# A change to a kernel

A Trainium2 kernel in Tile. Each change is traced through the code before it is run; then its result is given, and at the end why.

## The inputs

From the reference program:

~~~python
D_MODEL = 1024
BATCH = 1
SEQ = 256
DEPTH = 1
A_HEADS = 8
A_HEAD_DIM = 64
A_WIDTH = A_HEADS * A_HEAD_DIM
MOBA_BLOCK = 256
MOBA_TOPK = 3
MOBA_Q_CHUNK = 32
B_HEADS = 8
B_NOPE = 64
B_ROPE = 32
B_V = 64
B_WIDTH = B_HEADS * B_V
Q_LORA = 256
KV_LORA = 128
MLA_Q_BLOCK = 128
PEER_HEADS = 8
PEER_NKEYS = 128
PEER_EXPERTS = PEER_NKEYS * PEER_NKEYS
PEER_HALF = 128
PEER_QDIM = 2 * PEER_HALF
PEER_TOPK = 16
PEER_TOKEN_CHUNK = 128
ROPE_THETA = 10000.0
RMS_EPS = 1e-6
IN_WIDTHS = (A_WIDTH, A_WIDTH, A_WIDTH, Q_LORA, KV_LORA, B_ROPE, D_MODEL, D_MODEL)
IN_TOTAL = 3 * A_WIDTH + Q_LORA + KV_LORA + B_ROPE + 2 * D_MODEL
kernel_name = "hybrid_moba_mla_peer_block"
_drawn_inputs = setup_inputs
def setup_inputs(seed: int = 0) -> dict:
    key = jax.random.key(seed)
    ks = jax.random.split(key, 20)
    f32 = jnp.float32
    L = DEPTH
    def nrm(k, shape, scale):
        return jax.random.normal(k, shape, f32) * scale
    def gain(k, shape):
        return 1.0 + 0.02 * jax.random.normal(k, shape, f32)
    x = jax.random.normal(ks[0], (BATCH, SEQ, D_MODEL), f32)
    positions = jnp.broadcast_to(jnp.arange(SEQ, dtype=jnp.int32), (BATCH, SEQ))
    return {
        "x": x,
        "positions": positions,
        "mix_norm_g": gain(ks[1], (L, D_MODEL)),
        "w_in": nrm(ks[2], (L, D_MODEL, IN_TOTAL), D_MODEL ** -0.5),
        "q_norm_g": gain(ks[3], (L, Q_LORA)),
        "w_q_up": nrm(ks[4], (L, Q_LORA, B_HEADS * (B_NOPE + B_ROPE)), Q_LORA ** -0.5),
        "kv_norm_g": gain(ks[5], (L, KV_LORA)),
        "w_kv_up": nrm(ks[6], (L, KV_LORA, B_HEADS * (B_NOPE + B_V)), KV_LORA ** -0.5),
        "w_branch_a": nrm(ks[7], (L, A_WIDTH, D_MODEL), A_WIDTH ** -0.5),
        "w_branch_b": nrm(ks[8], (L, B_WIDTH, D_MODEL), B_WIDTH ** -0.5),
        "w_out": nrm(ks[9], (L, D_MODEL, D_MODEL), D_MODEL ** -0.5),
        "ffn_norm_g": gain(ks[10], (L, D_MODEL)),
        "w_peer_query": nrm(ks[11], (L, D_MODEL, PEER_HEADS * PEER_QDIM), D_MODEL ** -0.5),
        "peer_sub_keys_1": nrm(ks[12], (L, PEER_HEADS, PEER_NKEYS, PEER_HALF), PEER_HALF ** -0.5),
        "peer_sub_keys_2": nrm(ks[13], (L, PEER_HEADS, PEER_NKEYS, PEER_HALF), PEER_HALF ** -0.5),
        "peer_expert_u": nrm(ks[14], (L, PEER_EXPERTS, D_MODEL), D_MODEL ** -0.5),
        "peer_expert_v": nrm(ks[15], (L, PEER_EXPERTS, D_MODEL), (PEER_HEADS * PEER_TOPK) ** -0.5),
        "final_norm_g": gain(ks[16], (D_MODEL,)),
    }
def setup_inputs(seed=0):
    import zlib
    import numpy as np
    out = dict(_drawn_inputs(seed))
    spreads = {}
    factors = {'mix_norm_g': 8.0,
     'q_norm_g': 8.0,
     'kv_norm_g': 8.0,
     'ffn_norm_g': 45.906,
     'final_norm_g': 8.203}
    for name, (base, spread) in spreads.items():
        noise = np.random.default_rng([zlib.crc32(name.encode()), seed]).standard_normal(out[name].shape)
        drawn = base * np.exp(spread * noise) if base else spread * noise
        out[name] = __import__('jax').numpy.asarray(drawn.astype(out[name].dtype))
    for name, factor in factors.items():
        out[name] = (out[name] * factor).astype(out[name].dtype)
    return out
~~~

## The kernel

This version passes the check below.

~~~python
import math
from contextlib import ExitStack
import ml_dtypes
import numpy as np
import concourse.bass as bass
import concourse.tile as tile
from concourse import mybir
from concourse._compat import with_exitstack
F32 = mybir.dt.float32
F32R = mybir.dt.float32r
BF = mybir.dt.bfloat16
U32 = mybir.dt.uint32
I32 = mybir.dt.int32
AF = mybir.ActivationFunctionType
OP = mybir.AluOpType
AX = mybir.AxisListType
P = 128
T = 256
NT = 2
D = 1024
ND = 8
H = 8
EPS = 1e-6
NEG = -1.0e30
NA = 7
NCAND = 16 + 8 * NA + 8
CHUNKS = (416, 512, 512, 512, 512, 512, 512, 512)
SCALE_A = 1.0 / math.sqrt(64)
SCALE_B = 1.0 / math.sqrt(96)
NZ = 8
NB = 2
NP = 10
C_ID, C_FREQ, C_W = 0, 128, 176
B_ID, B_MASK, B_I16, B_IOTA, B_W = 0, 128, 384, 640, 1664
@with_exitstack
def block_kernel(ctx, tc, consts, constb, pos, x, g_mix, g_ffn, g_fin, w_in, g_q, w_qup, g_kv, w_kvup,
                 w_ba, w_bb, w_out, w_pq, keys, exp_u, exp_v, out):
    nc = tc.nc
    V, S, G, PE = nc.vector, nc.scalar, nc.gpsimd, nc.tensor
    ctx.enter_context(tc.manual_schedule())
    per = ctx.enter_context(tc.tile_pool(name="per", bufs=1))
    wp = ctx.enter_context(tc.tile_pool(name="wp", bufs=4))
    ps = ctx.enter_context(tc.tile_pool(name="ps", bufs=1, space=bass.MemoryType.PSUM))
    dram = ctx.enter_context(tc.tile_pool(name="dram", bufs=1, space=bass.MemoryType.DRAM))
    def acc():
        return ps.tile([P, 512], F32, name="acc", tag="acc", bufs=4)
    def sct():
        return ps.tile([P, 512], F32, name="sc", tag="sc", bufs=2)
    def trt():
        return ps.tile([P, 512], F32, name="tr", tag="tr", bufs=2)
    units = []
    def add(ap, w):
        units.append((ap, w))
        return len(units) - 1
    def flat_units(t, off, n, w):
        return [add(t[:, off + u * w: off + (u + 1) * w], w) for u in range(n)]
    def chunk_units(c):
        return flat_units(w_in, sum(CHUNKS[:c]) * 8, 4, 2 * CHUNKS[c])
    U_C = {c: chunk_units(c) for c in range(3)}
    U_QUP = flat_units(w_qup, 0, 2, 768)
    U_KVUP = flat_units(w_kvup, 0, 1, 1024)
    for c in range(3, 8):
        U_C[c] = chunk_units(c)
    U_BA = [flat_units(w_ba, 2048 * hf, 2, 1024) for hf in range(2)]
    U_BB = [flat_units(w_bb, 2048 * hf, 2, 1024) for hf in range(2)]
    U_OUT = {}
    for dq in range(2):
        for hf in range(2):
            for u in range(2):
                k = 4 * hf + 2 * dq + u
                U_OUT[hf, 2 * dq + u] = add(w_out[:, 1024 * k:1024 * (k + 1)], 1024)
    U_Q, U_U, U_V = {}, {}, {}
    def add_q(h):
        for c in range(2 * h, 2 * h + 2):
            units.append((w_pq[c * P:(c + 1) * P, :], 1024))
            U_Q[c] = len(units) - 1
    def add_u(j):
        units.append((exp_u[j], 1024))
        U_U[j] = len(units) - 1
    for h in range(H):
        add_q(h)
    for j in range(P):
        add_u(j)
    for j in range(P):
        units.append((exp_v[:, j, :], 1024))
        U_V[j] = len(units) - 1
    lo_eng = {i: True for c in range(4, 8) for i in U_C[c]}
    lo_eng.update({i: True for hf in range(2) for i in U_BA[hf]})
    lo_eng.update({U_Q[i]: True for i in range(16)})
    lo_eng.update({U_U[j]: True for j in range(NP)})
    raw, split = {}, {}
    state = {"dma": 0, "split": 0, "end": len(units)}
    def emit_dma():
        i = state["dma"]
        if i >= state["end"]:
            return
        ap, w = units[i]
        raw[i] = wp.tile([P, 1024], F32, name="raw")
        nc.sync.dma_start(raw[i][:, :w], ap)
        state["dma"] += 1
    def emit_split(later=None):
        i = state["split"]
        if i >= state["end"]:
            return
        while state["dma"] <= min(i + 3, state["end"] - 1):
            emit_dma()
        ap, w = units[i]
        r = raw.pop(i)
        hi = wp.tile([P, 1024], F32R, name="hi")
        lo = wp.tile([P, 1024], F32R, name="lo")
        S.activation(hi[:, :w], r[:, :w], AF.Copy)
        e = G if lo_eng.get(i) else V
        def lower():
            e.tensor_tensor(lo[:, :w], r[:, :w], hi[:, :w].bitcast(F32), op=OP.subtract)
        if later is None:
            lower()
        else:
            later.append(lower)
        split[i] = (hi, lo)
        state["split"] += 1
    def wget(i, ahead=2):
        while state["split"] <= min(i + ahead, state["end"] - 1):
            emit_split()
        return split.pop(i)
    def mm3(o, sh, sl, mh, ml, start, stop):
        PE.matmul(o, sh, mh, start=start, stop=False)
        PE.matmul(o, sh, ml, start=False, stop=False)
        PE.matmul(o, sl, mh, start=False, stop=stop)
    ident = per.tile([P, P], F32, name="ident")
    c16 = per.tile([P, B_IOTA - B_I16], BF, name="c16")
    i16b = c16.rearrange("p (a k) -> p a k", a=16)
    iota = per.tile([P, P, NB], BF, name="iota")
    small = per.tile([P, 64], F32, name="small")
    nc.gpsimd.memset(small[:, 63:64], -0.5)
    h2 = per.tile([P, ND, 2, T], F32R, name="h2")
    h2h, h2l = h2[:, :, 0], h2[:, :, 1]
    x2d = dram.tile([T, D], F32, name="x2d")
    gd = dram.tile([P * P * P, 1], F32, name="gd")
    gld = dram.tile([P, P, P], F32, name="gld")
    p1 = ExitStack()
    pb = p1.enter_context(tc.tile_pool(name="pb", bufs=1))
    def n4(name):
        return pb.tile([P, 1024], F32, name=name, tag="n4", bufs=8)
    def t8(name):
        return pb.tile([P, 8, T], F32R, name=name, tag="t8", bufs=4)
    zero = pb.tile([P, 512], F32, name="zero")
    nc.gpsimd.memset(zero, 0.0)
    ones = pb.tile([P, P], F32, name="ones")
    nc.gpsimd.memset(ones, 1.0)
    xt = [n4("x0"), n4("x1")]
    gr, g0 = n4("gr"), n4("g0")
    V.memset(gr, 0.0)
    nc.scalar.dma_start(g0[0:1, :], g_mix)
    nc.scalar.dma_start(ident, consts[:, C_ID:C_ID + P])
    freq = pb.tile([P, 48], F32, name="freq")
    nc.scalar.dma_start(freq, consts[:, C_FREQ:C_FREQ + 48])
    for hf in range(2):
        cs = slice(hf * 512, (hf + 1) * 512)
        for t in range(NT):
            nc.sync.dma_start(xt[t][:, cs], x[t * P:(t + 1) * P, cs])
            if hf == 0:
                emit_dma()
    for _ in range(2):
        emit_dma()
    zb = zero.bitcast(BF)
    def idle(n):
        o = sct()
        for _ in range(n):
            PE.matmul(o, zb[:, :P], zb[:, :512], start=True, stop=True)
    idle(5)
    gbp = [acc(), acc()]
    def spread(hf):
        cs = slice(hf * 512, (hf + 1) * 512)
        PE.matmul(gbp[hf], ones, gr[:, cs], start=True, stop=True)
    V.tensor_copy(gr[0:1, :512], g0[0:1, :512])
    V.tensor_copy(gr[0:1, 512:], g0[0:1, 512:])
    spread(0)
    idle(2)
    posi = pb.tile([P, 16], I32, name="posi")[:, :NT]
    nc.gpsimd.dma_start(posi, pos)
    gqb = pb.tile([P, 384], F32, name="gqb")
    cb = pb.tile([P, B_I16], BF, name="cb")
    identb = cb[:, B_ID:B_ID + P]
    maskb = cb[:, B_MASK:B_MASK + 2 * P]
    def late_constants():
        nc.gpsimd.dma_start(c16, constb[:, B_I16:B_IOTA])
        nc.gpsimd.dma_start(cb, constb[:, :B_I16])
    tok = small[:, 44:45]
    tokw = pb.tile([P, P], F32, name="tokw")
    zq = [0]
    def clear_gates():
        if zq[0] < NZ:
            w = P * P // NZ
            dst = gd[zq[0] * P * w:(zq[0] + 1) * P * w, :].rearrange("(p a c) o -> p a (c o)", p=P, c=512)
            nc.scalar.dma_start(dst, zero[:, None, :].to_broadcast([P, w // 512, 512]))
            zq[0] += 1
    def rsqrt_mean(ss, n):
        G.tensor_scalar(ss, ss, 1.0 / n, EPS, op0=OP.mult, op1=OP.add)
        G.tensor_tensor(ss, ss, small[:, 63:64], op=OP.pow)
    def quad_T(src, dh, dl, t, b0, nb=4, scale=None, ps_=trt, diag=None):
        tr = ps_()
        for b in range(nb):
            bs = slice(b * P, (b + 1) * P)
            if diag is None:
                PE.transpose(tr[:, bs], src[:, bs], ident)
            else:
                PE.matmul(tr[:, bs], src[:, bs], diag, start=True, stop=True)
        tv = tr[:, :nb * P].rearrange("p (b n) -> p b n", b=nb)
        dst = (slice(None), slice(b0, b0 + nb), slice(t * P, (t + 1) * P))
        if scale is None:
            S.activation(dh[dst], tv, AF.Copy)
            V.tensor_tensor(dl[dst], tv, dh[dst].bitcast(F32), op=OP.subtract)
        else:
            S.activation(dh[dst], tv, AF.Copy, scale=scale)
            V.scalar_tensor_tensor(dl[dst], tv, scale, dh[dst].bitcast(F32), op0=OP.mult, op1=OP.subtract)
    hTh, hTl = t8("hTh"), t8("hTl")
    xg = [n4("xg") for _ in range(NT)]
    def gain_mul(t, hf):
        cs = slice(hf * 512, (hf + 1) * 512)
        V.tensor_tensor(xg[t][:, cs], xt[t][:, cs], gbp[hf], op=OP.mult)
    def x_T(t, hf):
        quad_T(xg[t][:, hf * 512:(hf + 1) * 512], hTh, hTl, t, 4 * hf)
    rs1 = [small[:, t:t + 1] for t in range(NT)]
    def row_scales():
        for t in range(NT):
            junk = n4("junk")
            S.activation(junk, xt[t], AF.Square, accum_out=rs1[t])
            rsqrt_mean(rs1[t], D)
    nstep = [0]
    def step(ids, u, nd, w, th, tl, tiles, before=None, ahead=2):
        nstep[0] += 1
        if nstep[0] > 4 and nstep[0] % 4 == 0:
            clear_gates()
        hi, lo = wget(ids[u], ahead)
        for low in range(2):
            for t in range(NT):
                if before and not low:
                    before(t)
                sl = slice(t * P, (t + 1) * P)
                o = tiles[t][:, :w]
                for k in range(2):
                    db, ws = 2 * u + k, slice(k * w, (k + 1) * w)
                    if low:
                        PE.matmul(o, th[:, db, sl], lo[:, ws], start=False, stop=db == nd - 1)
                    else:
                        PE.matmul(o, th[:, db, sl], hi[:, ws], start=db == 0, stop=False)
                        PE.matmul(o, tl[:, db, sl], hi[:, ws], start=False, stop=False)
    def chunk(c, between=()):
        tiles = [acc(), acc()]
        for u in range(4):
            step(U_C[c], u, ND, CHUNKS[c], hTh, hTl, tiles)
            if u < len(between):
                between[u]()
        return tiles
    def first_chunk():
        tiles = [acc(), acc()]
        gain_mul(0, 0)
        gain_mul(1, 0)
        later = []
        emit_split(later)
        x_T(0, 0)
        x_T(1, 0)
        spread(1)
        later.pop()()
        gain_mul(0, 1)
        emit_split()
        gain_mul(1, 1)
        step(U_C[0], 0, ND, CHUNKS[0], hTh, hTl, tiles, ahead=1)
        step(U_C[0], 1, ND, CHUNKS[0], hTh, hTl, tiles, ahead=0, before=lambda t: t and x_T(0, 1))
        emit_split()
        x_T(1, 1)
        step(U_C[0], 2, ND, CHUNKS[0], hTh, hTl, tiles, ahead=1)
        nc.sync.dma_start(gqb[:, :256], g_q.to_broadcast([P, 256]))
        nc.sync.dma_start(gqb[:, 256:], g_kv.to_broadcast([P, 128]))
        step(U_C[0], 3, ND, CHUNKS[0], hTh, hTl, tiles)
        row_scales()
        late_constants()
        emit_split()
        return tiles
    def rope(dst, src, cs, sn, nh, half):
        tc_ = pb.tile([P, 512], F32, name="rc", tag="rc", bufs=2)
        ts_ = pb.tile([P, 512], F32, name="rs", tag="rs", bufs=2)
        w = nh * 2 * half
        sh = [P, nh, 2, half]
        s4 = src.rearrange("p h (z f) -> p h z f", z=2)
        V.tensor_tensor(tc_[:, :w].rearrange("p (h z f) -> p h z f", h=nh, z=2), s4,
                        cs[:, None, None, :].to_broadcast(sh), op=OP.mult)
        V.tensor_tensor(ts_[:, :w].rearrange("p (h z f) -> p h z f", h=nh, z=2), s4,
                        sn[:, None, None, :].to_broadcast(sh), op=OP.mult)
        c3 = tc_[:, :w].rearrange("p (h z) -> p h z", h=nh)
        s3 = ts_[:, :w].rearrange("p (h z) -> p h z", h=nh)
        G.tensor_tensor(dst[:, :, :half], c3[:, :, :half], s3[:, :, half:], op=OP.subtract)
        G.tensor_tensor(dst[:, :, half:], c3[:, :, half:], s3[:, :, :half], op=OP.add)
    posf = pb.tile([P, 32], F32, name="posf")[:, :NT]
    G.tensor_copy(posf, posi)
    ang = pb.tile([P, NT, 48], F32, name="ang")
    kk = pb.tile([P, NT, 48], F32, name="kk")
    kc = pb.tile([P, NT, 48], F32, name="kc")
    arg = pb.tile([P, 2, NT, 48], F32, name="arg")
    trig = pb.tile([P, 2, NT, 48], F32, name="trig")
    trs = pb.tile([P, 2, NT, 32], F32, name="trs")
    def token_numbers():
        V.scalar_tensor_tensor(tokw.rearrange("p (a k) -> p a k", a=8), i16b[:, :8], 16.0,
                               i16b.rearrange("p k a -> p a k")[:, :8], op0=OP.mult, op1=OP.add)
        V.tensor_copy(iota, tokw[:, :, None].to_broadcast([P, P, NB]))
        V.tensor_tensor(tokw, ident, tokw, op=OP.mult)
        V.tensor_reduce(tok, tokw, AX.X, OP.add)
    def angles():
        for t in range(NT):
            G.tensor_scalar(ang[:, t], freq, posf[:, t:t + 1], None, op0=OP.mult)
        MAGIC = 1.5 * 2.0 ** 23
        C1 = 6.28125
        C2 = float(np.float32(np.round((2 * math.pi - C1) * 2 ** 20) / 2 ** 20))
        C3 = 2 * math.pi - C1 - C2
        for w in range(2):
            G.tensor_scalar(kk, ang, 1.0 / (2 * math.pi), 0.25 if w == 0 else 0.0, op0=OP.mult, op1=OP.add)
            G.tensor_scalar(kk, kk, MAGIC, None, op0=OP.add)
            G.tensor_scalar(kk, kk, MAGIC, None, op0=OP.subtract)
            a = arg[:, w]
            for c, prev in ((C1, ang), (C2, a), (C3, a)):
                G.tensor_scalar(kc, kk, -c, None, op0=OP.mult)
                G.tensor_tensor(a, kc, prev, op=OP.add)
            if w == 0:
                G.tensor_scalar(a, a, math.pi / 2, None, op0=OP.add)
            G.tensor_scalar(a, a, 3.1415925, -3.1415925, op0=OP.min, op1=OP.max)
    def sines():
        S.activation(trig, arg, AF.Sin)
        for t in range(NT):
            V.tensor_scalar(trs[:, :, t], trig[:, :, t, :32], rs1[t], None, op0=OP.mult)
    angles()
    lat = first_chunk()
    sines()
    cTh = pb.tile([P, 3, T], F32R, name="cTh")
    cTl = pb.tile([P, 3, T], F32R, name="cTl")
    kpe = pb.tile([P, NT, 32], F32, name="kpe")
    cn = [n4("cn"), n4("cn")]
    def latent_sums(t):
        c = cn[t]
        S.activation(c[:, :416], lat[t][:, :416], AF.Copy, scale=rs1[t])
        for k, (a, b) in enumerate(((0, 256), (256, 384))):
            ss = small[:, 4 + 2 * t + k:5 + 2 * t + k]
            S.activation(c[:, 512 + a:512 + b], c[:, a:b], AF.Square, accum_out=ss)
            rsqrt_mean(ss, b - a)
    def latent_norm(t):
        c = cn[t]
        for k, (a, b) in enumerate(((0, 256), (256, 384))):
            ss = small[:, 4 + 2 * t + k:5 + 2 * t + k]
            V.scalar_tensor_tensor(c[:, 512 + a:512 + b], c[:, a:b], ss, gqb[:, a:b], op0=OP.mult, op1=OP.mult)
        rope(kpe[:, t:t + 1, :], c[:, None, 384:416], trig[:, 0, t, 32:48], trig[:, 1, t, 32:48], 1, 16)
    for t in range(NT):
        latent_sums(t)
    qk_n = [n4("qk"), n4("qk")]
    qaT = pb.tile([P, 4, T], F32, name="qaT", tag="t4", bufs=4)
    kaT = pb.tile([P, 4, T], F32, name="kaT", tag="t4", bufs=4)
    def qa_evac(tiles, which):
        for t in range(NT):
            rope(qk_n[t][:, which * 512:(which + 1) * 512].rearrange("p (h z) -> p h z", h=H),
                 tiles[t].rearrange("p (h z) -> p h z", h=H), trs[:, 0, t], trs[:, 1, t], H, 32)
    def qa_T(which, dst):
        for t in range(NT):
            tr = trt()
            for b in range(4):
                PE.transpose(tr[:, b * P:(b + 1) * P],
                             qk_n[t][:, which * 512 + b * P:which * 512 + (b + 1) * P], ident)
            S.activation(dst[:, :, t * P:(t + 1) * P], tr.rearrange("p (b n) -> p b n", b=4), AF.Copy)
    qps = chunk(1, (lambda: latent_norm(0), lambda: latent_norm(1)))
    qa_evac(qps, 0)
    for t in range(NT):
        quad_T(cn[t][:, 512:], cTh, cTl, t, 0, nb=3)
    kps = chunk(2, (token_numbers,))
    qa_evac(kps, 1)
    qa_T(0, qaT)
    qb_n = [n4("qb"), n4("qb")]
    kb_n = [n4("kb"), n4("kb")]
    vb = [pb.tile([P, 512], F32, name="vb", tag="v", bufs=4) for _ in range(NT)]
    va = [pb.tile([P, 512], F32, name="va", tag="v", bufs=4) for _ in range(NT)]
    for hf in range(2):
        tiles = [acc(), acc()]
        hi, lo = wget(U_QUP[hf])
        for t in range(NT):
            sl = slice(t * P, (t + 1) * P)
            for b in range(2):
                bs = slice(b * 384, (b + 1) * 384)
                mm3(tiles[t][:, :384], cTh[:, b, sl], cTl[:, b, sl], hi[:, bs], lo[:, bs], b == 0, b == 1)
        for t in range(NT):
            src = tiles[t][:, :384].rearrange("p (h z) -> p h z", h=4)
            dst = qb_n[t][:, hf * 384:(hf + 1) * 384].rearrange("p (h z) -> p h z", h=4)
            S.activation(dst[:, :, :64], src[:, :, :64], AF.Copy)
            rope(dst[:, :, 64:], src[:, :, 64:], trig[:, 0, t, 32:48], trig[:, 1, t, 32:48], 4, 16)
    hi, lo = wget(U_KVUP[0])
    for hf in range(2):
        for t in range(NT):
            sl = slice(t * P, (t + 1) * P)
            kd = kb_n[t][:, :768].rearrange("p (h z) -> p h z", h=H)
            ku = acc()
            cs = slice(hf * 512, (hf + 1) * 512)
            mm3(ku, cTh[:, 2, sl], cTl[:, 2, sl], hi[:, cs], lo[:, cs], True, True)
            kv = ku.rearrange("p (h z) -> p h z", h=4)
            S.activation(kd[:, 4 * hf:4 * hf + 4, :64], kv[:, :, :64], AF.Copy)
            V.tensor_copy(vb[t][:, hf * 256:(hf + 1) * 256].rearrange("p (h z) -> p h z", h=4), kv[:, :, 64:])
            if hf == 0:
                G.tensor_copy(kd[:, :, 64:], kpe[:, t:t + 1, :].to_broadcast([P, H, 32]))
    vps = chunk(3)
    qa_T(1, kaT)
    for t in range(NT):
        S.activation(va[t], vps[t], AF.Copy, scale=rs1[t])
    qbT = t8("qbT")
    kbT = t8("kbT")
    def mla_T(src, dst, t, hf):
        tr = acc()
        for b in range(4):
            h = 4 * hf + b
            PE.transpose(tr[:96, b * P:(b + 1) * P], src[t][:, h * 96:(h + 1) * 96], ident)
        V.tensor_copy(dst.bitcast(F32)[:96, 4 * hf:4 * hf + 4, t * P:(t + 1) * P],
                      tr[:96].rearrange("p (b n) -> p b n", b=4))
    mla_steps = [(s, d, t, hf) for s, d in ((qb_n, qbT), (kb_n, kbT)) for t in range(NT) for hf in range(2)]
    ya = pb.tile([P, NT, 512], F32, name="ya", tag="y", bufs=2)
    yb = pb.tile([P, NT, 512], F32, name="yb", tag="y", bufs=2)
    heads = []
    for h in range(H):
        r = slice((h % 2) * 64, (h % 2) * 64 + 64)
        heads.append((qaT[r, h // 2, :], kaT[r, h // 2, :], va, h, SCALE_A, ya))
    for h in range(H):
        heads.append((qbT.bitcast(F32)[:96, h, :], kbT.bitcast(F32)[:96, h, :], vb, h, SCALE_B, yb))
    live = {}
    def att_a(i):
        q, k, v, h, sc, y = heads[i]
        s = sct()
        PE.matmul(s[:, :256], q[:, 128:], k, start=True, stop=False, skip_group_check=True)
        PE.matmul(s[:, 256:384], q[:, :128], k[:, :128], start=False, stop=False, skip_group_check=True)
        PE.matmul(s[:, 128:384], identb, maskb, start=False, stop=True, skip_group_check=True)
        st = pb.tile([P, 16], F32, name="st", tag="st", bufs=4)
        V.tensor_reduce(st[:, 0:1], s[:, 256:384], AX.X, OP.max)
        V.tensor_reduce(st[:, 1:2], s[:, :256], AX.X, OP.max)
        V.tensor_scalar(st[:, 2:4], st[:, 0:2], -sc, None, op0=OP.mult)
        p = pb.tile([P, 384], F32, name="p", tag="p", bufs=2)
        S.activation(p[:, :128], s[:, 256:384], AF.Exp, bias=st[:, 2:3], scale=sc, accum_out=st[:, 4:5])
        S.activation(p[:, 128:], s[:, :256], AF.Exp, bias=st[:, 3:4], scale=sc, accum_out=st[:, 5:6])
        live[i] = (p, st)
    def att_b(i):
        p, st = live[i]
        tr = trt()
        for b in range(3):
            PE.transpose(tr[:, b * P:(b + 1) * P], p[:, b * P:(b + 1) * P], ident)
        pt = pb.tile([P, 384], F32, name="pt", tag="pt", bufs=2)
        V.tensor_copy(pt, tr[:, :384])
        live[i] = (pt, st, tr)
    def att_c(i):
        q, k, v, h, sc, y = heads[i]
        pt, st, tr = live.pop(i)
        hs = slice(h * 64, (h + 1) * 64)
        PE.matmul(tr[:, 384:448], pt[:, :128], v[0][:, hs], start=True, stop=True)
        PE.matmul(tr[:, 448:512], pt[:, 128:256], v[0][:, hs], start=True, stop=False)
        PE.matmul(tr[:, 448:512], pt[:, 256:384], v[1][:, hs], start=False, stop=True)
        V.reciprocal(st[:, 6:8], st[:, 4:6])
        V.tensor_tensor(y[:, :, hs], tr[:, 384:512].rearrange("p (t z) -> p t z", t=2),
                        st[:, 6:8, None].to_broadcast([P, 2, 64]), op=OP.mult)
    tg = [[pb.tile([P, 1024], F32, name=f"tg{g}{t}") for t in range(NT)] for g in range(2)]
    rsh = small[:, 12:14]
    V.tensor_scalar(rsh, small[:, 0:2], 0.5, None, op0=OP.mult)
    yT = {}
    def y_T(y, g, t):
        if t == 0:
            yT[g] = [pb.tile([P, 4, T], F32R, name=f"yT{g}{k}", tag="t4", bufs=4) for k in range(2)]
        quad_T(y[:, t], yT[g][0], yT[g][1], t, 0, ps_=acc)
    def gate_gen(c):
        tiles = [acc(), acc()]
        for u in range(4):
            step(U_C[4 + c], u, ND, 512, hTh, hTl, tiles)
            if u == 3:
                for t in range(NT):
                    S.activation(tg[c // 2][t][:, (c % 2) * 512:(c % 2 + 1) * 512], tiles[t], AF.Tanh,
                                 scale=rsh[:, t:t + 1])
            yield
    def branch_gen(g, hf):
        tiles = [acc(), acc()]
        cs = slice(hf * 512, (hf + 1) * 512)
        for u in range(2):
            step((U_BA, U_BB)[g][hf], u, 4, 512, yT[g][0], yT[g][1], tiles)
            if u == 1:
                for t in range(NT):
                    V.scalar_tensor_tensor(tg[g][t][:, cs], tg[g][t][:, cs], 1.0, tiles[t], op0=OP.add, op1=OP.mult)
                    if g == 1:
                        V.tensor_tensor(tg[1][t][:, cs], tg[1][t][:, cs], tg[0][t][:, cs], op=OP.add)
            yield
    def fillers():
        for c in range(4):
            yield from gate_gen(c)
        for hf in range(2):
            yield from branch_gen(0, hf)
    fill = fillers()
    def filler():
        next(fill, None)
    NHD = 2 * H
    for i in range(NHD + 2):
        if i < NHD:
            att_a(i)
        if i < 8:
            mla_T(*mla_steps[i])
        filler()
        if 0 < i <= NHD:
            att_b(i - 1)
        if i > 1:
            att_c(i - 2)
        if i in (11, 12):
            y_T(ya, 0, i - 11)
    filler()
    for t in range(NT):
        y_T(yb, 1, t)
    filler()
    filler()
    mTh, mTl = t8("mTh"), t8("mTl")
    def merge_T(hf):
        for t in range(NT):
            quad_T(tg[1][t][:, hf * 512:(hf + 1) * 512], mTh, mTl, t, 4 * hf, scale=0.5)
    for _ in branch_gen(1, 0):
        pass
    bb1 = branch_gen(1, 1)
    next(bb1)
    merge_T(0)
    for _ in bb1:
        pass
    gb = n4("gb")
    nc.gpsimd.dma_start(gb, g_ffn.to_broadcast([P, D]))
    wo = [[acc(), acc()], [acc(), acc()]]
    for hf in range(2):
        for u in range(2):
            step({k: U_OUT[hf, k] for k in range(4)}, u, ND, 512, mTh, mTl, wo[hf])
            if (hf, u) == (0, 0):
                merge_T(1)
    x2 = [n4("x2") for _ in range(NT)]
    hg = [n4("hg") for _ in range(NT)]
    ss2 = small[:, 32:38]
    dg = [gqb[:, t * P:(t + 1) * P] for t in range(NT)]
    def residual(t, a, b, k, last_part=None):
        cs = slice(a, b)
        if last_part is None:
            V.tensor_tensor(x2[t][:, cs], wo[a // 512][t][:, a % 512:a % 512 + b - a], xt[t][:, cs], op=OP.add)
        else:
            V.tensor_tensor(x2[t][:, cs], x2[t][:, cs], last_part[:, :b - a], op=OP.add)
        S.activation(tg[0][t][:, cs], x2[t][:, cs], AF.Square, accum_out=ss2[:, 2 * k + t:2 * k + t + 1])
    def h2_gain(t, a, b):
        V.tensor_tensor(hg[t][:, a:b], x2[t][:, a:b], gb[:, a:b], op=OP.mult)
    def h2_T(t, hf, ps_=trt):
        quad_T(hg[t][:, hf * 512:(hf + 1) * 512], h2h, h2l, t, 4 * hf, ps_=ps_, diag=dg[t])
    wl = {(hf, u): wget(U_OUT[hf, 2 + u], 0) for hf in range(2) for u in range(2)}
    def out_mm(t, a, b, own=None):
        sl = slice(t * P, (t + 1) * P)
        hf, c0 = divmod(a, 512)
        for k in range(4):
            hi, lo = wl[hf, k // 2]
            cs = slice((k % 2) * 512 + c0, (k % 2) * 512 + c0 + b - a)
            o = wo[hf][t][:, c0:c0 + b - a] if own is None else own[:, :b - a]
            mm3(o, mTh[:, 4 + k, sl], mTl[:, 4 + k, sl], hi[:, cs], lo[:, cs], own is not None and k == 0, k == 3)
    def sq_sum(t, k, last=False):
        ss = ss2[:, t:t + 1]
        if k == 0:
            V.tensor_scalar(ss, ss, 1.0 / D, EPS, op0=OP.mult, op1=OP.add)
        else:
            V.scalar_tensor_tensor(ss, ss2[:, 2 * k + t:2 * k + t + 1], 1.0 / D, ss, op0=OP.mult, op1=OP.add)
        if last:
            G.tensor_tensor(ss, ss, small[:, 63:64], op=OP.pow)
            S.activation(dg[t], ident, AF.Copy, scale=ss)
    for hf in range(2):
        out_mm(0, 512 * hf, 512 * hf + 512)
        residual(0, 512 * hf, 512 * hf + 512, hf)
        h2_gain(0, 512 * hf, 512 * hf + 512)
        sq_sum(0, hf, hf == 1)
    lower = []
    emit_split(lower)
    out_mm(1, 0, 512)
    residual(1, 0, 512, 0)
    h2_gain(1, 0, 512)
    out_mm(1, 512, 768)
    residual(1, 512, 768, 1)
    V.tensor_tensor(x2[1][:, 768:], wo[1][1][:, 256:], xt[1][:, 768:], op=OP.add)
    sq_sum(1, 0)
    h2_gain(1, 512, 768)
    sq_sum(1, 1)
    own = sct()
    out_mm(1, 768, 1024, own)
    residual(1, 768, 1024, 2, own)
    h2_gain(1, 768, 1024)
    sq_sum(1, 2, True)
    lower.pop()()
    h2_T(0, 0, acc)
    h2_T(0, 1)
    idle(2)
    h2_T(1, 0)
    h2_T(1, 1, acc)
    for t in range(NT):
        nc.sync.dma_start(x2d[t * P:(t + 1) * P, :], x2[t])
    p1.close()
    mp = ctx.enter_context(tc.tile_pool(name="mp", bufs=1))
    gm = mp.tile([P, P, T], F32, name="gm")
    at = [0]
    def temp(cols):
        a = at[0]
        n = -(-cols // T)
        at[0] = a + n
        return gm[:, P - a - n:P - a, :].rearrange("p a b -> p (a b)")[:, :cols]
    HG = H // 2
    BT = [(t, g) for t in range(NT) for g in range(2)]
    def chk(ap):
        return ap.rearrange("p (c h k) -> p c h k", c=2, h=HG)
    kt = temp(2 * H * P).rearrange("p (c n) -> p c n", n=P)
    nc.sync.dma_start(kt, keys)
    mval = {b: chk(temp(P)) for b in BT}
    midx = {b: chk(temp(P).bitcast(U32)) for b in BT}
    cand = {b: temp(HG * NCAND).rearrange("p (h c) -> p h c", h=HG) for b in BT}
    bpos = {b: temp(HG * 16).bitcast(U32).rearrange("p (h k) -> p h k", h=HG) for b in BT}
    best = {b: temp(64).rearrange("p (h k) -> p h k", h=HG) for b in BT}
    dec = temp(6 * 64).rearrange("p (c k) -> p c k", c=6)
    oh = temp(1024).bitcast(BF).rearrange("p (h a k) -> p h a k", h=H, a=16)
    ix = temp(P).bitcast(BF).rearrange("p (h z) -> p h z", z=2)
    ab = temp(64).bitcast(BF).rearrange("p (c h k) -> p c h k", c=2, h=HG)
    rep = [temp(P) for _ in range(2)]
    ij = temp(P).rearrange("p (c k) -> p c k", c=2)
    sel = temp(3 * P).rearrange("p (c k) -> p c k", c=3)
    gate = [mp.tile([P, 64], F32, name=f"gate{g}") for g in range(2)]
    addr = [mp.tile([P, 64], U32, name=f"addr{g}") for g in range(2)]
    ijT = mp.tile([P, 2, P], BF, name="ijT")
    gTh = mp.tile([P, P], F32R, name="gTh")
    gTl = mp.tile([P, P], F32, name="gTl")
    gsum = small[:, 48:52]
    T0, T1 = slice(0, P), slice(P, T)
    held = []
    gp = ctx.enter_context(tc.tile_pool(name="gp", bufs=4))
    def spill():
        while held:
            k, g = held.pop()
            nc.sync.dma_start(gld[k], g)
    def gelu_in(j, so, keep=False):
        S.activation(gm[:, j, T0], so[:, T0], AF.Gelu)
        gl = gp.tile([P, P], F32, name="gs", bufs=3)
        S.activation(gl, so[:, T1], AF.Gelu)
        if keep:
            V.tensor_tensor(gm[:, j, T1], gm[:, j, T1], gl, op=OP.mult)
        else:
            spill()
            held.append((j, gl))
    def u_mm(j):
        hi, lo = wget(U_U[j])
        s = sct()
        so = s[:, :T]
        for b in range(ND):
            bs = slice(b * P, (b + 1) * P)
            PE.matmul(so, hi[:, bs], h2h[:, b, :], start=b == 0, stop=False)
            PE.matmul(so, hi[:, bs], h2l[:, b, :], start=False, stop=False)
            PE.matmul(so, lo[:, bs], h2h[:, b, :], start=False, stop=b == ND - 1)
        return so
    def u_narrow(j, keep=False):
        gelu_in(j, u_mm(j), keep)
    def u_wide(j):
        hi, lo = wget(U_U[j])
        s = trt() if j & 2 else sct()
        for b in range(ND):
            PE.matmul(s, hi[:, b * P:(b + 1) * P], h2[:, b].rearrange("p z n -> p (z n)"), start=b == 0, stop=False)
        for b in range(ND):
            PE.matmul(s[:, :T], lo[:, b * P:(b + 1) * P], h2h[:, b, :], start=False, stop=b == ND - 1)
        return s
    def u_sum(s):
        u = gp.tile([P, T], F32, name="us", tag="us", bufs=3)
        S.activation(u, s[:, T:], AF.Copy)
        V.tensor_tensor(u, u, s[:, :T], op=OP.add)
        return u
    pend = []
    def u_block(j, keep=False, between=None):
        u = u_sum(pend[0][1]) if pend else None
        if between:
            between()
        new = j, u_wide(j)
        if pend:
            gelu_in(pend.pop()[0], u, keep)
        pend.append(new)
    def u_end(keep=False):
        j, s = pend.pop()
        gelu_in(j, u_sum(s), keep)
    qs = {}
    p2 = ExitStack()
    qp = p2.enter_context(tc.tile_pool(name="qp", bufs=1))
    def query(n):
        hi, lo = wget(U_Q[n])
        q = sct()
        for k, (w, m) in enumerate(((hi, h2h), (hi, h2l), (lo, h2h))):
            for b in range(ND):
                PE.matmul(q[:, :T], w[:, b * P:(b + 1) * P], m[:, b, :], start=k == 0 and b == 0, stop=k == 2 and b == ND - 1)
        qs[n] = qp.tile([P, T], F32, name="qt", bufs=4)
        S.activation(qs[n], q[:, :T], AF.Copy)
    def scores(n):
        s = acc()[:, :T].rearrange("p (t n) -> p t n", t=NT)
        qt = qs.pop(n)
        for t in range(NT):
            PE.matmul(s[:, t, :], qt[:, t * P:(t + 1) * P], kt[:, n, :], start=True, stop=True)
        g, r = divmod(n // 2, HG)
        top16([(mval[t, g][:, n % 2, r, :], midx[t, g][:, n % 2, r, :], s[:, t, :], rep[t]) for t in range(NT)])
    def top16(jobs):
        n = range(len(jobs))
        for val, idx, src, r in jobs:
            V.max(val[:, 0:8], src)
        for val, idx, src, r in jobs:
            V.match_replace(r, val[:, 0:8], src, -3.0e38)
        for val, idx, src, r in jobs:
            V.max_index(idx[:, 0:8], val[:, 0:8], src)
        for val, idx, src, r in jobs:
            V.max(val[:, 8:16], r)
        for val, idx, src, r in jobs:
            V.max_index(idx[:, 8:16], val[:, 8:16], r)
    def candidates(b):
        m, c = mval[b], cand[b]
        V.tensor_tensor(c[:, :, 0:16], m[:, 0, :, 0:1].to_broadcast([P, HG, 16]), m[:, 1], op=OP.add)
        V.tensor_tensor(c[:, :, 16:16 + 8 * NA].rearrange("p h (a b) -> p h a b", a=NA),
                        m[:, 0, :, 1:1 + NA, None].to_broadcast([P, HG, NA, 8]),
                        m[:, 1, :, None, 0:8].to_broadcast([P, HG, NA, 8]), op=OP.add)
        V.tensor_tensor(c[:, :, 16 + 8 * NA:], m[:, 0, :, 1 + NA:16],
                        m[:, 1, :, 0:1].to_broadcast([P, HG, 8]), op=OP.add)
    def retrieve_top(b, h):
        c, pos = cand[b], bpos[b]
        top16([(best[b][:, h + k, :], pos[:, h + k, :], c[:, h + k, :], rep[k][:, :NCAND]) for k in range(2)])
    def gates(b):
        t, g = b
        return sel[:, 2, g * 64:(g + 1) * 64] if t else gate[g]
    def gate_in(b):
        V.tensor_tensor(gates(b).rearrange("p (h k) -> p h k", h=HG), best[b],
                        best[b][:, :, 0:1].to_broadcast([P, HG, 16]), op=OP.subtract)
    def gate_exp(b):
        S.activation(gates(b), gates(b), AF.Exp)
    def gate_norm(b):
        e = gates(b).rearrange("p (h k) -> p h k", h=HG)
        V.tensor_reduce(gsum, e, AX.X, OP.add)
        V.reciprocal(gsum, gsum)
        V.tensor_tensor(e, e, gsum[:, :, None].to_broadcast([P, HG, 16]), op=OP.mult)
    def decode(b):
        d = dec
        pf = bpos[b].rearrange("p h k -> p (h k)")
        V.tensor_copy(ix, midx[b].rearrange("p c h k -> p (c h k)")[:, :, None].to_broadcast([P, P, 2]))
        V.tensor_scalar(d[:, 0].bitcast(U32), pf, 3, None, op0=OP.logical_shift_right)
        V.tensor_scalar(d[:, 1].bitcast(U32), pf, 7, None, op0=OP.bitwise_and)
        V.tensor_copy(d[:, 4], pf)
        V.tensor_copy(d[:, 3], d[:, 0].bitcast(U32))
        V.tensor_copy(d[:, 5], d[:, 1].bitcast(U32))
        V.tensor_scalar(d[:, 0], d[:, 3], 1.0, 8.0, op0=OP.is_equal, op1=OP.mult)
        V.scalar_tensor_tensor(d[:, 5], d[:, 4], 15.5 + 8 * NA, d[:, 5], op0=OP.is_lt, op1=OP.mult)
        V.tensor_scalar(d[:, 3], d[:, 3], -1.0, 0.0, op0=OP.add, op1=OP.max)
        V.tensor_tensor(ab[:, 1].rearrange("p h k -> p (h k)"), d[:, 5], d[:, 0], op=OP.add)
        V.scalar_tensor_tensor(ab[:, 0].rearrange("p h k -> p (h k)"), d[:, 4], -float(8 + 8 * NA), d[:, 3],
                               op0=OP.add, op1=OP.max)
    def pick_keys(b, k):
        abv = ab.rearrange("p c h k -> p (c h) k")
        if k == 0:
            V.tensor_tensor(oh, abv[:, :, None, :].to_broadcast([P, H, 16, 16]),
                            i16b[:, None, :, :].to_broadcast([P, H, 16, 16]), op=OP.is_equal)
            return
        o2 = oh.rearrange("p h a (k z) -> p (h a) k z", z=2)
        V.tensor_tensor(o2, o2, ix[:, :, None, :].to_broadcast([P, P, 8, 2]), op=OP.mult)
    def fold_keys(b):
        n = 8
        while n > 1:
            V.tensor_tensor(oh[:, :, :n], oh[:, :, :n], oh[:, :, n:2 * n], op=OP.add)
            n //= 2
        o4 = oh.rearrange("p (c h) a k -> p c h a k", c=2)
        t, g = b
        dst = sel[:, 0:2, g * 64:(g + 1) * 64] if t else ij
        V.tensor_tensor(dst.rearrange("p c (h k) -> p c h k", h=HG), o4[:, :, :, 0], o4[:, :, :, 1], op=OP.add)
        if t == 0:
            V.scalar_tensor_tensor(ij[:, 0], ij[:, 1], float(P), ij[:, 0], op0=OP.mult, op1=OP.add)
            V.tensor_scalar(addr[g], ij[:, 0], float(P), tok, op0=OP.mult, op1=OP.add)
    SYNC = mybir.DependencyInfo(mybir.DependencyClass.Sync, mybir.DependencyReason.DATA)
    ends = []
    def post(g):
        for h in range(HG):
            own = []
            for k in range(16):
                c = slice(16 * h + k, 16 * h + k + 1)
                i = nc.gpsimd.indirect_dma_start(
                    out=gd[:, :], out_offset=bass.IndirectOffsetOnAxis(ap=addr[g][:, c], axis=0),
                    in_=gate[g][:, c], in_offset=None, compute_op=OP.add if g or h else OP.bypass).ins
                nc.gpsimd.nop()
                for m in own:
                    tc.declare_no_dep(i, m, reason="other experts")
                if k == 0:
                    for m in ends:
                        tc.add_manual_dep(i, m.name, SYNC, reason="same tokens, next head")
                own.append(i)
            ends[:] = own
    BO = ((0, 0), (1, 0), (0, 1), (1, 1))
    def find():
        for b in BO:
            candidates(b)
            retrieve_top(b, 0)
            yield
            retrieve_top(b, 2)
            gate_in(b)
            yield
    def read():
        for b in BO:
            decode(b)
            yield
            yield
            pick_keys(b, 0)
            yield
            if b == BO[0]:
                for e in BO:
                    gate_exp(e)
            yield
            pick_keys(b, 1)
            yield
            gate_norm(b)
            fold_keys(b)
            if b[0] == 0:
                post(b[1])
            yield
            yield
    work = find()
    for n in range(2 * H):
        query(n)
        if n:
            scores(n - 1)
        if n > H and n % 2:
            next(work)
    done = [0]
    def more_u(n):
        for _ in range(n):
            (u_narrow if done[0] < NP else u_block)(done[0])
            done[0] += 1
    more_u(1)
    scores(2 * H - 1)
    p2.close()
    for _ in range(4):
        more_u(1)
        next(work)
    while done[0] < NP - 2:
        more_u(1)
    for _ in read():
        more_u(1)
    def index_T():
        tr = trt()
        for k in range(2):
            PE.transpose(tr[:, k * P:(k + 1) * P], sel[:, k], ident)
        S.activation(ijT, tr[:, :2 * P].rearrange("p (k n) -> p k n", k=2), AF.Copy)
    def gate_T():
        tr = trt()
        PE.transpose(tr[:, :P], sel[:, 2], ident)
        S.activation(gTh, tr[:, :P], AF.Copy)
        V.tensor_tensor(gTl, tr[:, :P], gTh.bitcast(F32), op=OP.subtract)
    more_u(1)
    index_T()
    gate_T()
    more_u(1)
    p3 = ExitStack()
    op = p3.enter_context(tc.tile_pool(name="op", bufs=2))
    NQ = P // NB
    ohi, ohj, ohw, gps = {}, {}, {}, {}
    def onehots(q):
        if q < NQ:
            qs_ = slice(q * NB, (q + 1) * NB)
            ohj[q] = op.tile([P, P, NB], BF, name="oj")
            V.tensor_tensor(ohj[q], ijT[:, 1, None, qs_].to_broadcast([P, P, NB]), iota, op=OP.is_equal)
            ohi[q] = op.tile([P, NB, P], F32R, name="oi")
            V.tensor_tensor(ohi[q], ijT[:, 0, qs_, None].to_broadcast([P, NB, P]),
                            iota[:, None, :, 0].to_broadcast([P, NB, P]), op=OP.is_equal)
    def weigh(q):
        if q < NQ:
            o = ohj.pop(q)
            ohw[q] = op.tile([P, NB, 2, P], F32R, name="ow")
            for k in range(NB):
                t = slice(q * NB + k, q * NB + k + 1)
                S.activation(ohw[q][:, k, 0], o[:, :, k], AF.Copy, scale=gTh.bitcast(F32)[:, t])
                V.tensor_scalar(ohw[q][:, k, 1], o[:, :, k], gTl[:, t], None, op0=OP.mult)
    def scatter(q):
        oi, ow = ohi.pop(q), ohw.pop(q)
        gps[q] = acc().rearrange("p (t z n) -> p t z n", t=NB, z=2)
        for k in range(NB):
            PE.matmul(gps[q][:, k], oi[:, k], ow[:, k], start=True, stop=True)
    def place(q):
        gv = gps.pop(q).rearrange("p t z n -> p z n t")
        dst = gm[:, :, P + q * NB:P + (q + 1) * NB]
        S.activation(dst, gv[:, 0], AF.Copy)
        V.tensor_tensor(dst, dst, gv[:, 1], op=OP.add)
    onehots(0)
    weigh(0)
    onehots(1)
    more_u(1)
    def pair(q):
        weigh(q + 1)
        onehots(q + 2)
    for q in range(NQ):
        scatter(q)
        u_block(done[0], between=lambda: pair(q))
        done[0] += 1
        place(q)
        if q % 3 == 2:
            more_u(1)
    u_end()
    spill()
    p3.close()
    NS = done[0]
    while done[0] < P - 5:
        u_block(done[0], True)
        done[0] += 1
    if pend:
        u_end(True)
    vp = ctx.enter_context(tc.tile_pool(name="vp", bufs=6))
    av, rl = {}, {}
    gview = gd.rearrange("(j i t) o -> j i (t o)", j=P, i=P)
    def reload(j):
        if j < P:
            rl[j] = gp.tile([P, T], F32, name="rl", tag="us", bufs=3)
            i = nc.sync.dma_start(rl[j][:, T0], gview[j]).ins
            for m in ends:
                tc.add_manual_dep(i, m.name, SYNC, reason="gates of all heads")
            if j < NS:
                nc.sync.dma_start(rl[j][:, T1], gld[j])
    def a_mult(j):
        if j < P:
            w = T if j < NS else P
            V.tensor_tensor(gm[:, j, :w], gm[:, j, :w], rl.pop(j)[:, :w], op=OP.mult)
    def a_split(j):
        ah = vp.tile([P, T], F32R, name="ah", tag="s1")
        al = vp.tile([P, T], F32R, name="al", tag="s1")
        S.activation(ah, gm[:, j, :], AF.Copy)
        V.tensor_tensor(al, gm[:, j, :], ah.bitcast(F32), op=OP.subtract)
        av[j] = (ah, al)
    yo = [[acc(), acc()], [acc(), acc()]]
    LAST = 3
    def v_mm(j, t, a=0, b=1024, own=None):
        hi, lo, ah, al = vv[j]
        sl = slice(t * P, (t + 1) * P)
        cuts = [(c, min(c + 512, b)) for c in range(a, b, 512)]
        for st, mv in ((ah, hi), (ah, lo), (al, hi)):
            for c, d in cuts:
                o = yo[t][c // 512][:, c % 512:c % 512 + d - c] if own is None else own[:, :d - c]
                last = P - 1 - LAST if own is None and (t, c) == (1, 512) else P - 1
                PE.matmul(o, st[:, sl], mv[:, c:d], start=j == (0 if own is None else P - LAST) and mv is hi and st is ah,
                          stop=j == last and st is al)
    vv = {}
    for j in range(3):
        reload(j)
    for j in range(done[0], P):
        if j == P - 3:
            a_mult(0)
            a_mult(1)
            a_split(0)
        u_narrow(j, True)
    for j in range(P):
        if j + 1 < P:
            a_split(j + 1)
        a_mult(j + 2)
        reload(j + 3)
        vv[j] = (*wget(U_V[j]), *av.pop(j))
        if j < P - LAST:
            for t in range(NT):
                v_mm(j, t)
            del vv[j]
    def spent(k):
        return gm[:, 4 * k:4 * k + 4, :].rearrange("p a b -> p (a b)")
    xr = [spent(t) for t in range(NT)]
    gf, xo = spent(2), spent(3)
    xg = [spent(4 + t) for t in range(NT)]
    for t in range(NT):
        nc.sync.dma_start(xr[t], x2d[t * P:(t + 1) * P, :])
    nc.sync.dma_start(gf, g_fin.to_broadcast([P, D]))
    ssf = small[:, 40:44]
    ssl = small[:, 52:53]
    def last_add(t, a, b, ss, own=None):
        cs = slice(a, b)
        p = yo[t][a // 512][:, a % 512:a % 512 + b - a] if own is None else own[:, :b - a]
        V.tensor_tensor(xr[t][:, cs], xr[t][:, cs], p, op=OP.add)
        S.activation(xo[:, cs], xr[t][:, cs], AF.Square, accum_out=ss)
    def last_gain(e, t, a, b):
        e.tensor_tensor(xg[t][:, a:b], xr[t][:, a:b], gf[:, a:b], op=OP.mult)
    def last_sum(t, part=None, last=False):
        ss = ssf[:, t:t + 1]
        if part is None:
            V.tensor_scalar(ss, ss, 1.0 / D, EPS, op0=OP.mult, op1=OP.add)
        else:
            V.scalar_tensor_tensor(ss, part, 1.0 / D, ss, op0=OP.mult, op1=OP.add)
        if last:
            G.tensor_tensor(ss, ss, small[:, 63:64], op=OP.pow)
    def finish(t, a, b, e, q):
        ss = ssf[:, t:t + 1]
        if e is S:
            S.activation(xg[t][:, a:b], xg[t][:, a:b], AF.Copy, scale=ss)
        else:
            e.tensor_scalar(xg[t][:, a:b], xg[t][:, a:b], ss, None, op0=OP.mult)
        q.dma_start(out[t * P:(t + 1) * P, a:b], xg[t][:, a:b])
    for j in range(P - LAST, P):
        v_mm(j, 0)
    for j in range(P - LAST, P):
        v_mm(j, 1, 0, 512)
    own = [trt(), sct()]
    for k in range(2):
        for j in range(P - LAST, P):
            v_mm(j, 1, 512 + 256 * k, 768 + 256 * k, own[k])
    s0, s1 = ssf[:, 2:3], ssf[:, 3:4]
    last_add(0, 0, 512, ssf[:, 0:1])
    last_gain(G, 0, 0, 512)
    last_add(0, 512, 1024, s0)
    V.tensor_tensor(xr[1][:, 512:], xr[1][:, 512:], yo[1][1], op=OP.add)
    last_gain(V, 0, 512, 1024)
    last_sum(0)
    last_sum(0, s0, True)
    last_add(1, 0, 512, ssf[:, 1:2])
    finish(0, 0, 512, V, nc.sync)
    finish(0, 512, 1024, G, nc.sync)
    last_add(1, 512, 768, s1, own[0])
    last_add(1, 768, 1024, ssl, own[1])
    last_sum(1)
    last_sum(1, s1)
    last_gain(V, 1, 512, 1024)
    last_sum(1, ssl, True)
    V.scalar_tensor_tensor(xg[1][:, :512], xr[1][:, :512], ssf[:, 1:2], gf[:, :512], op0=OP.mult, op1=OP.mult)
    nc.sync.dma_start(out[P:2 * P, :512], xg[1][:, :512])
    finish(1, 512, 1024, S, nc.scalar)
_OUTS = [((T, D), 'float32')]
def _constants():
    c = np.zeros((P, C_W), np.float32)
    c[:, C_ID:C_ID + P] = np.eye(P)
    for o, dim in ((0, 64), (32, 32)):
        f = np.float32(10000.0) ** (-np.arange(0, dim, 2, dtype=np.float32) / np.float32(dim))
        c[:, C_FREQ + o:C_FREQ + o + dim // 2] = f.astype(np.float32)
    b = np.zeros((P, B_W), np.float32)
    b[:, B_ID:B_ID + P] = np.eye(P)
    b[:, B_MASK:B_MASK + 2 * P] = np.where(np.arange(2 * P)[None, :] % P <= np.arange(P)[:, None], 0.0, NEG)
    b[:, B_I16:B_I16 + 256] = np.repeat(np.arange(16), 16)
    b[:, B_IOTA:B_IOTA + 1024] = np.repeat(np.arange(P), 8)
    return c, b.astype(ml_dtypes.bfloat16)
def _layout(x, positions, mix_norm_g, w_in, q_norm_g, w_q_up, kv_norm_g, w_kv_up, w_branch_a, w_branch_b,
            w_out, ffn_norm_g, w_peer_query, peer_sub_keys_1, peer_sub_keys_2, peer_expert_u,
            peer_expert_v, final_norm_g):
    def halves(a, nd, n):
        a = np.asarray(a)[0].reshape(nd, P, 2, n)
        return a.transpose(1, 2, 0, 3).reshape(P, 2 * nd * n)
    c32, c16 = _constants()
    w = np.asarray(w_in)[0]
    edges = {0: 1536, 1: 0, 2: 512, 3: 1024, 4: 1952, 5: 2464, 6: 2976, 7: 3488}
    wi = np.concatenate([w[:, edges[c]:edges[c] + n].reshape(8, P, n).transpose(1, 0, 2).reshape(P, 8 * n)
                         for c, n in enumerate(CHUNKS)], axis=1)
    wq = np.asarray(w_peer_query)[0].reshape(8, P, 16, P).transpose(2, 1, 0, 3).reshape(16 * P, 1024)
    k1, k2 = np.asarray(peer_sub_keys_1)[0], np.asarray(peer_sub_keys_2)[0]
    kt = np.stack([k1, k2], axis=1).transpose(3, 0, 1, 2).reshape(P, 16, P)
    u = np.asarray(peer_expert_u)[0].reshape(P, P, 8, P).transpose(1, 3, 2, 0).reshape(P, P, 1024)
    v = np.asarray(peer_expert_v)[0].reshape(P, P, 1024)
    return {
        "consts": c32,
        "constb": c16,
        "pos": np.asarray(positions).reshape(NT, P).T,
        "x": np.asarray(x)[0],
        "g_mix": np.asarray(mix_norm_g),
        "g_ffn": np.asarray(ffn_norm_g),
        "g_fin": np.asarray(final_norm_g)[None],
        "w_in": wi,
        "g_q": np.asarray(q_norm_g),
        "w_qup": halves(w_q_up, 2, 384),
        "g_kv": np.asarray(kv_norm_g),
        "w_kvup": np.asarray(w_kv_up)[0],
        "w_ba": halves(w_branch_a, 4, 512),
        "w_bb": halves(w_branch_b, 4, 512),
        "w_out": halves(w_out, 8, 512),
        "w_pq": wq,
        "keys": kt,
        "exp_u": u,
        "exp_v": v,
    }
def kernel(**inputs):
    import concourse.bacc as _bacc
    import concourse.tile as _tile
    from concourse import mybir as _mybir
    from concourse.bass_utils import run_bass_kernel_spmd as _run
    nc = _bacc.Bacc("TRN2", target_bir_lowering=False, num_devices=1)
    arrays, args = {}, []
    for name, a in _layout(**inputs).items():
        a = np.ascontiguousarray(a)
        arrays[f"in_{name}_dram"] = a
        args.append(nc.dram_tensor(f"in_{name}_dram", a.shape, _mybir.dt.from_np(a.dtype), kind="ExternalInput").ap())
    for i, (shape, dtype) in enumerate(_OUTS):
        dt = _mybir.dt.from_np(np.dtype(dtype))
        args.append(nc.dram_tensor(f"out_{i}_dram", shape, dt, kind="ExternalOutput").ap())
    with _tile.TileContext(nc) as tc:
        block_kernel(tc, *args)
    r = _run(nc, [arrays], core_ids=[0])
    return r.results[0]["out_0_dram"].reshape(1, T, D)
~~~

## The check

Each version is built for the chip and then run in the instruction-level simulator with its race detector on. The run must end, and the outputs must be finite and agree with the reference within bounds. A version can fail by a data race, a semaphore race, a deadlock, NaN or inf, wrong values, a read of memory that it has not written, or a refusal by the build. The simulator fills memory that was never written with NaN and refuses most reads of bytes that still belong to an earlier tile. Tile gives a tile its slot at its first write; tiles of one tag take their slots in the order in which the code first writes them, while other ready work may be reordered; a deadlock over slots is found when the kernel is built.

## Change 1, to the kernel above

~~~diff
--- before.py
+++ after.py
@@ -158,10 +158,8 @@
         cs = slice(hf * 512, (hf + 1) * 512)
         for t in range(NT):
             nc.sync.dma_start(xt[t][:, cs], x[t * P:(t + 1) * P, cs])
-            if hf == 0:
-                emit_dma()
-    for _ in range(2):
-        emit_dma()
+        for _ in range(2):
+            emit_dma()
     zb = zero.bitcast(BF)
     def idle(n):
         o = sct()
@@ -256,9 +254,9 @@
         tiles = [acc(), acc()]
         gain_mul(0, 0)
         gain_mul(1, 0)
+        x_T(0, 0)
         later = []
         emit_split(later)
-        x_T(0, 0)
         x_T(1, 0)
         spread(1)
         later.pop()()
@@ -891,15 +889,9 @@
         place(q)
         if q % 3 == 2:
             more_u(1)
-    u_end()
     spill()
     p3.close()
-    NS = done[0]
-    while done[0] < P - 5:
-        u_block(done[0], True)
-        done[0] += 1
-    if pend:
-        u_end(True)
+    NS = done[0] - 1
     vp = ctx.enter_context(tc.tile_pool(name="vp", bufs=6))
     av, rl = {}, {}
     gview = gd.rearrange("(j i t) o -> j i (t o)", j=P, i=P)
@@ -912,7 +904,7 @@
             if j < NS:
                 nc.sync.dma_start(rl[j][:, T1], gld[j])
     def a_mult(j):
-        if j < P:
+        if j in rl:
             w = T if j < NS else P
             V.tensor_tensor(gm[:, j, :w], gm[:, j, :w], rl.pop(j)[:, :w], op=OP.mult)
     def a_split(j):
@@ -934,14 +926,13 @@
                 PE.matmul(o, st[:, sl], mv[:, c:d], start=j == (0 if own is None else P - LAST) and mv is hi and st is ah,
                           stop=j == last and st is al)
     vv = {}
-    for j in range(3):
-        reload(j)
+    ahead = {P - 4: (lambda: reload(0),), P - 3: (lambda: a_mult(0), lambda: reload(1)),
+             P - 2: (lambda: a_mult(1), lambda: a_split(0), lambda: reload(2)), P - 1: (lambda: a_mult(2),)}
     for j in range(done[0], P):
-        if j == P - 3:
-            a_mult(0)
-            a_mult(1)
-            a_split(0)
-        u_narrow(j, True)
+        for f in ahead.get(j, ()):
+            f()
+        u_block(j, True)
+    u_end(True)
     for j in range(P):
         if j + 1 < P:
             a_split(j + 1)
@@ -1007,8 +998,8 @@
     last_add(1, 768, 1024, ssl, own[1])
     last_sum(1)
     last_sum(1, s1)
+    last_sum(1, ssl, True)
     last_gain(V, 1, 512, 1024)
-    last_sum(1, ssl, True)
     V.scalar_tensor_tensor(xg[1][:, :512], xr[1][:, :512], ssf[:, 1:2], gf[:, :512], op0=OP.mult, op1=OP.mult)
     nc.sync.dma_start(out[P:2 * P, :512], xg[1][:, :512])
     finish(1, 512, 1024, S, nc.scalar)
~~~

### Trace

1. Hunks in order.
   - Preamble: the sync-queue order of the `xt` loads and the first `raw` tiles changes (tag `raw`, 4 slots).
   - `first_chunk`: `x_T(0, 0)` moves ahead of `emit_split(later)` (tags `tr`, `hi`, `lo`).
   - After the q loop: `u_end()`, the `while` and the conditional `u_end(True)` go, and `NS = done[0] - 1`.
   - `a_mult`: the guard becomes `j in rl`.
   - Tail of the expert loop: `reload`, `a_mult` and `a_split` come from the dict `ahead`, and `u_block(j, True)` plus `u_end(True)` replace `u_narrow` (tags `us`, `gs`, `s1`, `sc`, `tr`).
   - End: `last_sum(1, ssl, True)` precedes `last_gain(V, 1, 512, 1024)`.

2. Preamble. The old order gave x, unit 0, x, unit 1, x, x, units 2 and 3. The new order gives x, x, units 0 and 1, x, x, units 2 and 3. Both emit four units into four `raw` slots, and `state["dma"]` ends at 4. All four `xt` pieces are still loaded before `gain_mul` and `row_scales` read them. No slot is reused here, so nothing can block on a slot.

3. `first_chunk`. Does the move disturb the deferred `lower`? `emit_split(later)` has i=0 and min(0+3, end-1)=3; dma is 4, so it emits no DMA. It writes `hi` 0 on S and defers `lo` 0. `x_T(0, 0)` needs only `xg[0]` from `gain_mul(0, 0)`, plus `ident`, a `tr` tile and `hTh`/`hTl`. `later.pop()()` still comes before the second `emit_split`, which puts unit 4 into raw slot 0 and writes `lo` 1. Thus `lo` 0 is first written before `lo` 1, and raw slot 0 has had its last reader. It closes.

4. The value of `done[0]` after the q loop. One from `more_u(1)`, four in the find loop: 5. The `while` goes to NP-2=8. `read()` yields seven times per block over four blocks, 28: 36. Three single calls: 39. The q loop adds 64 blocks and, for q=2,5,...,62, 21 more: 124. The last trip, q=63, has 63%3=0, so its `u_block(123)` is the last. The removed `while done[0] < P - 5` tested 124 < 123 and did nothing.

5. Is block 123 lost or scaled wrongly? On leaving the loop, `pend` holds (123, s), and `held` holds the gelu of 122. `spill()` writes `gld[122]`. With NS=123, `reload(j)` reads `gld[j]` for j up to 122 only, so the unwritten `gld[123]` is never read. `u_block(124, True)` runs `u_sum` on 123 and then `gelu_in(123, u, True)`, which writes `gm[:, 123, T0]` and multiplies `gm[:, 123, T1]` by its gelu. That half must hold gates first: `place(q)` writes `gm[:, :, P+2q:P+2q+2]` for all rows, and `place(63)` precedes. `a_mult(123)` uses w=P, so T1 is multiplied once. Rows 0 to 122 get T1 through `gld` and w=T. The two sides agree.

6. The last blocks. j runs 124, 125, 126, 127, each with `keep` true; each handles the pending one before it, and `u_end(True)` handles 127. Every row 123 to 127 is done exactly once, and `pend` ends empty. `temp` rows at the top of `gm` hold `sel`, `kt` and others; their last readers come before the q loop.

7. PSUM slots. 123&2 is nonzero: `tr`. 124 and 125 take the two `sc` slots, 126 and 127 the two `tr` slots. At 124, `u_sum(123)` reads its tile before `u_wide(124)`. While 127 is written, 126 still waits in the other `tr` slot; the slot of 127 belonged to a tile already read. Each tile is a whole 512-column bank, and its first matmul has `start`. The low part adds into columns 0 to 255 of the same tile. The Trainium skill's PSUM page says a start clears the bits of a bank in the written quadrants; here no other group is open in that bank.

8. Can tag `us` with three slots deadlock? First writes run u122, rl0, u123, rl1, u124, rl2, u125, u126, u127, rl3.
   - rl0 replaces u120, read in block 121.
   - u123 replaces u121, and rl1 replaces u122; both were read by their gelus.
   - u124 replaces u123, whose gelu was in block 124.
   - rl2 replaces rl0, whose `a_mult(0)` is issued at j=125 before `u_block(125)`.
   - u125 replaces u124, whose gelu was in block 125.
   - u126 replaces rl1: `a_mult(1)` opens j=126.
   - u127 replaces u125, whose gelu was in block 126.
   - rl3 replaces rl2: `a_mult(2)` comes at j=127, before `u_end`.
   
   Every releaser stands before the waiter in program order, so there is no cycle. The sync queue's reloads wait on such releases and on `ends`.

9. `a_mult` and `a_split` in the main loop. At j=0: `a_split(1)` needs `a_mult(1)`, done at 126. `a_mult(2)` finds 2 already popped and skips, so there is no double product and no KeyError. `reload(3)` follows. At j=1: `a_split(2)` follows the `a_mult(2)` of trip 127; `a_mult(3)` finds rl3. A middle trip, j=60: `a_split(61)`, `a_mult(62)`, `reload(63)`. At j=124, `reload(127)`; at 125, `a_mult(127)`; at 126, `a_split(127)`; beyond that the guard skips. `s1` holds six tiles: at j=127 those of 125, 126 and 127, exactly six.

10. Do the reloads keep their ordering? `reload(0)` still adds Sync dependencies from each member of `ends` and reads `gview[0]`. It is issued no earlier than before, well after `post(1)`. The spill of row 122 on sync and the later load of `gld[122]` are tracked through the tile `gld`. The Trainium skill's DMA page warns that one queue does not order two DMAs; the generated semaphore on that DRAM tile does.

11. Weights. `wget(U_U[127])` splits ahead to V0 and V1, and `wget(U_V[0])` adds V2. `u_block` consumes `hi` and `lo` at once, so at most three of four slots are live. `gs` has three slots, and gl122 goes out through `spill()`. `vp` opens after `p3.close()`, as before, with unchanged sizes.

12. The final swap. `last_sum(1, ssl, True)` writes `ssf[:, 1:2]` on V and then G from `ssl`, which the accumulating Square wrote. `last_gain` reads `xr[1]` and `gf` and writes `xg[1][:, 512:]`. The two are disjoint; the later scaled product on V and `finish` on S read the result of the G power through tracked dependencies.

13. Weighing. The riskiest new access is the T1 product of row 123, and `NS = done[0] - 1` with `place(63)` ahead closes it. The `us` rotation closes by the early `a_mult` calls. The forecast is a pass with values equal up to summation order.

Verdict before the run: it passes the check (chance of passing: 93 in 100).

### Result

The version passed the check. It also gave the right result on a Trainium2 chip.

## Why change 1 passed

A near version produced NaN or inf:

~~~text
NonfiniteError: gld_76 has 16384 nan elements, 100%
~~~

From that version to this one:

~~~diff
--- before.py
+++ after.py
@@ -892,5 +892,5 @@
     spill()
     p3.close()
-    NS = done[0]
+    NS = done[0] - 1
     vp = ctx.enter_context(tc.tile_pool(name="vp", bufs=6))
     av, rl = {}, {}
~~~

The easiest place to break was the count of rows whose T1 half goes through `gld`. The code fixes it: `done[0]` is 39 before the q loop and rises by 64 + 21 to 124.

`u_block(123)` finishes only row 122. It puts 122 in `held`, and the following `spill()` stores `gld[122]`. Row 123 stays in `pend`. `u_block(124, True)` finishes it with `keep` set: `gelu_in` multiplies `gm[:, 123, T1]` in place and stores nothing in `gld`. The gates were already there, since `place(63)` precedes it.

`NS = done[0] - 1` gives 123, so `if j < NS` stops at `gld[122]` and `w = T if j < NS else P` leaves T1 of row 123 alone.

The near version has `NS = done[0]`, 124, so `reload(123)` loads `gld[123]`, which nothing writes. The message reports 16384 NaN elements, 100%: exactly one 128 × 128 slice, not the whole tensor. It does not print the slice index, but row 123 is the only one both below 124 and unwritten. The rule that unwritten memory is NaN is the checker's. In that version `a_mult(123)` would also multiply T1 by that data.

The trace in hindsight. The forecast was right. Steps 4 and 5 decided it: 124 blocks issued, row 123 pending, `gld[123]` never written or read. The near run confirms that an `NS` of 124 is one too many. Step 8's order of first writes and step 9's single `a_mult(2)` recount correctly, and the pass agrees with them.

On step 7's "126 still waits in the other `tr` slot": `u_block(127)` issues `u_sum` of 126 before `u_wide(127)`, but on other engines. The slot taken by 127 was that of 123, read in block 124, so its conclusion stands. Step 10 is false in "It is issued no earlier than before": the old code ran `u_end()` for row 123 and stored `gld[123]` before `reload(0)`, while the new code issues `reload(0)` before `u_sum` of row 123 and without that store ahead of it on sync. It still follows `post(1)` and keeps its dependencies on `ends`, so the ordering holds. No step rested on left-out lines.

To carry over. When a pipelined loop is no longer drained before a mode switch, recount which item is still pending, and check that the bound used by later reloads counts completed stores, not issued blocks.
